# A change to a kernel

A Trainium2 kernel in Tile for eight cores. Each change is traced through the code before it is run; then its result is given, and at the end why.

## The inputs

From the reference program:

~~~python
D_MODEL = 1024
BATCH = 1
SEQ = 512
DEPTH = 1
LRU_WIDTH = 1024
LRU_HEADS = 16
LRU_HEAD_DIM = LRU_WIDTH // LRU_HEADS
LRU_CONV = 4
LRU_C = 8.0
HYENA_WIDTH = 1024
HYENA_ORDER = 2
HYENA_CONV = 3
FILTER_EMB = 33
FILTER_BANDS = (FILTER_EMB - 1) // 2
FILTER_HIDDEN = 64
DECAY_FAST = 0.3
DECAY_SLOW = 1.5
DECAY_TARGET = 1e-2
N_BRANCHES = 2
IN_COLS = 2 * LRU_WIDTH + (HYENA_ORDER + 1) * HYENA_WIDTH + N_BRANCHES * D_MODEL
N_EXPERTS = 16
CAPACITY_FACTOR = 2
D_FF_EXPERT = 2 * D_MODEL
EPS = 1e-6
kernel_name = "hybrid_rglru_hyena_ecmoe_encoder"
~~~

The reference program's inputs, by name, type and shape, before any split over the cores:

~~~text
x: bfloat16 [1, 512, 1024]
g_mix: bfloat16 [1, 1024]
w_in: bfloat16 [1, 1024, 7168]
conv_a_w: bfloat16 [1, 4, 1024]
conv_a_b: bfloat16 [1, 1024]
lru_w_r: bfloat16 [1, 2, 16, 64, 64]
lru_b_r: bfloat16 [1, 2, 1024]
lru_w_i: bfloat16 [1, 2, 16, 64, 64]
lru_b_i: bfloat16 [1, 2, 1024]
lru_lambda: bfloat16 [1, 2, 1024]
w_a_out: bfloat16 [1, 1024, 1024]
conv_b_w: bfloat16 [1, 3, 3072]
conv_b_b: bfloat16 [1, 3072]
filt_w1: bfloat16 [1, 33, 64]
filt_b1: bfloat16 [1, 64]
filt_w2: bfloat16 [1, 64, 64]
filt_b2: bfloat16 [1, 64]
filt_w3: bfloat16 [1, 64, 4096]
filt_freq: bfloat16 [1, 2, 64]
filt_bias: bfloat16 [1, 2, 1024]
w_b_out: bfloat16 [1, 1024, 1024]
w_o: bfloat16 [1, 1024, 1024]
g_ffn: bfloat16 [1, 1024]
w_router: bfloat16 [1, 1024, 16]
w_gate: bfloat16 [1, 16, 1024, 2048]
w_up: bfloat16 [1, 16, 1024, 2048]
w_down: bfloat16 [1, 16, 2048, 1024]
g_final: bfloat16 [1024]
~~~

## The kernel

This version passes the check below. Parts that the changes do not touch are left out, as marked.

~~~python
import math
import ml_dtypes
import numpy as np
import concourse.bass as bass
from concourse.libnrt import ArmIdentity, get_dma_mask_from_physical
from concourse import mybir
ALL = ("core_a", "core_b", "hbm")
BF = mybir.dt.bfloat16
FH = mybir.dt.float16
F32 = mybir.dt.float32
ACT = mybir.ActivationFunctionType
ALU = mybir.AluOpType
AX = mybir.AxisListType
EPS = 1e-6
SQ = 8.0
CONTIG = "R (a b) f -> S (R a) b f"
GROUPS = [list(range(8))]
XS = 64.0
DEPTH = 5
def input_shard_spec():
    return {
        "conv_a_w": (None, None, ALL),
        "conv_a_b": (None, ALL),
        "lru_w_r": (None, None, ALL, None, None),
        "lru_b_r": (None, None, ALL),
        "lru_w_i": (None, None, ALL, None, None),
        "lru_b_i": (None, None, ALL),
        "lru_lambda": (None, None, ALL),
        "filt_bias": (None, None, ALL),
        "w_a_out": (None, None, ALL),
        "w_b_out": (None, None, ALL),
        "w_o": (None, None, ALL),
        "w_gate": (None, ALL, None, None),
        "w_up": (None, ALL, None, None),
        "w_down": (None, ALL, None, None),
    }
def _consts():
    n = np.arange(512)
    ph = 2.0 * np.pi * (((2 * n[:, None] + 1) * (2 * n[None, :] + 1)) % 4096) / 4096.0
    dft = np.cos(ph).reshape(4, 128, 512).transpose(1, 0, 2).reshape(128, 2048).astype(np.float16)
    ident = np.eye(128).astype(np.float16)
    identx = (np.eye(128) * XS).astype(np.float16)
    identb = np.eye(128).astype(ml_dtypes.bfloat16)
    tri = (np.arange(128)[:, None] < np.arange(128)[None, :]).astype(np.float16)
    al = (np.pi * (2 * n + 1) / 2048.0).reshape(4, 128).T
    t = n.reshape(4, 128).T
    sgn = np.where(np.arange(128) % 2 == 0, 1.0, -1.0)[:, None]
    cf = np.concatenate(
        [np.cos(al) / 32.0, np.sin(al) / 32.0, -np.sin(al) / 32.0, -t / 511.0, sgn], 1
    ).astype(np.float32)
    cf2 = np.concatenate([np.eye(128), np.tile(np.arange(64)[None, :], (128, 1)), np.arange(128)[:, None] % 64], 1).astype(np.float32)
    tt = np.linspace(0.0, 1.0, 512)
    w = 2.0 * math.pi / 512 * n
    f = np.linspace(1e-4, 15, 16)
    z = np.concatenate([tt[:, None], np.cos(w[:, None] * f), -np.sin(w[:, None] * f)], 1)
    z = np.ascontiguousarray(np.concatenate([z, np.ones((512, 1))], 1).T).astype(np.float32)
    dl = np.abs(np.linspace(math.log(1e-2) / 1.5, math.log(1e-2) / 0.3, 1024)).astype(np.float32)
    dcy = np.concatenate([-tt[:, None] * dl[None, :], -(tt + 1.0 / 511)[:, None] * dl[None, :]], 0)
    dcy = np.exp(dcy).reshape(2, 4, 128, 8, 128).transpose(3, 2, 0, 1, 4).reshape(1024, 1024).astype(np.float16)
    return dict(
        dec=dcy, dft=dft, ident=ident, identb=identb, tri=tri, cf=cf, cf2=cf2, z=z, identx=identx
    )
def kernel(tc, ins, outs):
    nc = tc.nc
    out = outs[0]
    cd = {k: nc.inline_tensor(a, name=f"cst_{k}") for k, a in _consts().items()}
    pid = nc.sync.partition_id()
    pidv = nc.vector.partition_id()
    with (
        tc.sbuf_pool(name="big", bufs=1) as bigp,
        tc.sbuf_pool(name="cst", bufs=1) as cp,
        tc.psum_pool(name="ps", bufs=8) as pp,
    ):
        def ps(shape=(128, 512), dt=F32):
            return pp.tile(list(shape), dt, name="ps")
        def big(kb, shape, dt, name):
            return bigp.tile(list(shape), dt, name=name, offset=int(kb * 1024))
        def sm(shape, dt, name):
            return cp.tile(list(shape), dt, name=name)
        S, A, P = nc.sync, nc.scalar, nc.gpsimd
        V, T = nc.vector, nc.tensor
        ET = mybir.EngineType
        with tc.manual_schedule(engines={ET.PE, ET.Activation, ET.DVE, ET.Pool, ET.SP}):
            x_sb = big(0, [128, 4, 1024], BF, "x_sb")
            xv = ins["x"][0].rearrange("(t p) d -> p t d", p=128)
            ident = sm([128, 128], FH, "ident")
            identb = sm([128, 128], BF, "identb")
            zt = big(30, [34, 512], F32, "zt")
            w1b = sm([34, 64], BF, "w1b")
            w2b = sm([65, 64], BF, "w2b")
            fqb = sm([65, 2, 64], BF, "fqb")
            prA = sm([16, 128], BF, "prA")
            prB = sm([32, 128], BF, "prB")
            cf = sm([128, 17], F32, "cf")
            pre = sm([128, 1], F32, "pre")
            zero = sm([128, 512], FH, "zero")
            tri = sm([128, 128], FH, "tri")
            identx = sm([128, 128], FH, "identx")
            iota = sm([128, 64], FH, "iota")
            cf2 = sm([128, 193], F32, "cf2")
            gfin = sm([128, 2, 64], BF, "gfin")
            nhalf = sm([128, 4], F32, "nhalf")
            V.memset(pre[:], 0.0)
            V.memset(zero[:], 0.0)
            V.memset(prA[:], 0.0)
            V.memset(prB[:], 0.0)
            w_in = big(16, [128, 7, 8, 128], BF, "w_in")
            wv = ins["w_in"][0].rearrange("(k p) (g c) -> p k g c", p=128, c=1024)
            def load_win(g):
                S.dma_start(out=w_in[:, g], in_=wv[:, :, g, bass.ds(pid * 128, 128)])
            own = lambda ap3: ap3[:, :, bass.ds(pid * 128, 128)]
            def warm(n):
                d = ps()
                for _ in range(n):
                    T.matmul(d[:], zero[:, 0:128], zero[:], start=True, stop=True)
# ... lines 116 to 122 left out
            A.dma_start(out=w2b[0:64, :], in_=ins["filt_w2"][0])
            nc.scalar.activation(pre[:], pre[:], ACT.Sin)
            P.dma_start(out=fqb[:], in_=ins["filt_freq"][0:1].broadcast_to([65, 2, 64]))
            P.dma_start(out=w1b[0:33, :], in_=ins["filt_w1"][0])
# ... lines 127 to 135 left out
            S.dma_start(
                out=prB[9:18, :],
                in_=ins["conv_b_w"][0].rearrange("k (g c) -> (k g) c", c=1024)[:, bass.ds(pid * 128, 128)],
            )
            S.dma_start(
                out=prB[18:21, :],
                in_=ins["conv_b_b"][0].rearrange("(g c) -> g c", g=3)[:, bass.ds(pid * 128, 128)],
            )
            load_win(2)
# ... lines 145 to 151 left out
            dec = big(44, [128, 2, 4, 128], FH, "dec")
            S.dma_start(out=dec[:].rearrange("p d t c -> p (d t c)"), in_=cd["dec"][bass.ds(pid * 128, 128), :])
            dft = big(32, [128, 2, 4, 512], FH, "dft")
            S.dma_start(out=dft[:, 0].rearrange("p b c -> p (b c)"), in_=cd["dft"][:, :])
# ... lines 156 to 161 left out
            for tl, nm in ((wb, "w_b_out"), (wa, "w_a_out"), (wo, "w_o")):
                S.dma_start(out=tl[:], in_=ins[nm][0].rearrange("(p k) c -> p k c", p=128))
            S.dma_start(out=wr[:], in_=ins["w_router"][0, bass.ds(pid * 128, 128), :])
            S.dma_start(
                out=gfin[:],
                in_=ins["g_final"].rearrange("(h d) -> h d", h=2)[None, :, bass.ds(pid * 64, 64)].broadcast_to(
                    [128, 2, 64]
                ),
            )
            MAGIC = 12582912.0
# ... lines 172 to 175 left out
            def reduce_arg(l, mps):
                V.tensor_scalar(mv[l][:], mps[:], MAGIC, MAGIC, op0=ALU.add, op1=ALU.subtract)
                V.tensor_tensor(mu[l][:], mps[:], mv[l][:], op=ALU.subtract)
            warm(9)
# ... lines 180 to 193 left out
            )
            V.tensor_scalar(rs[:], ss[:], 1.0 / 1024, EPS, op0=ALU.mult, op1=ALU.add)
            P.tensor_tensor(rs[:], rs[:], nhalf[:], op=ALU.pow)
            for gi, nm in enumerate(("lru_w_r", "lru_w_i")):
# ... lines 198 to 203 left out
            V.scalar_tensor_tensor(w2[:], w2b[:], 1.0 / (2.0 * math.pi), fqb[:, 1], op0=ALU.mult, op1=ALU.mult)
            nc.scalar.activation(h1[0:64, :], mu[0][:], ACT.Sin, scale=6.283185)
            V.tensor_copy(pca[:], p_ps[:])
            tps = [ps((128, 2, 512), FH) for _ in range(4)]
# ... lines 208 to 219 left out
            for k in range(8):
                if k in (2, 5, 7):
                    nc.scalar.activation(xnT[:, k, :], tps[k // 2][:, k % 2], ACT.Copy, scale=pca[:, k : k + 1])
                else:
                    V.tensor_scalar(xnT[:, k, :], tps[k // 2][:, k % 2], pca[:, k : k + 1], None, op0=ALU.mult)
                if k == 1:
                    V.tensor_scalar(mv[1][:], mp1[:], MAGIC, MAGIC, op0=ALU.add, op1=ALU.subtract)
                if k == 4:
                    V.tensor_tensor(mu[1][:], mp1[:], mv[1][:], op=ALU.subtract)
                if k == 5:
                    nc.scalar.activation(h2[:, 0:512], mu[1][:], ACT.Sin, scale=6.283185)
            V.tensor_copy(pc[:], pb_ps[:])
            hs = sm([128, 2], F32, "hs")
            hs2 = sm([128, 2], F32, "hs2")
            nc.scalar.activation(hs[:], pca[:, 8:10], ACT.Softplus, scale=-1.0)
            axp = sm([128, 515], FH, "axp")
            P.memset(axp[:, 0:2], 0.0)
# ... lines 237 to 249 left out
            def proj(g):
                p = ps()
                for k in range(8):
                    T.matmul(p[:], w_in[:, g, k, :], xnT[:, k, :], start=(k == 0), stop=(k == 7))
                return p
            def convb_mm(i):
                p = ps()
                for k in range(3):
                    T.matmul(p[:], dg[:, 4 + 3 * k + i, :], hyp[:, i, k : k + 512], start=(k == 0), stop=(k == 2))
                return p
            def convb_out(i, p, dst):
                if i == 0:
                    nc.scalar.activation(dst, p[:], ACT.Identity, bias=pc[:, 18:19])
                else:
                    nc.scalar.activation(dst, p[:], ACT.Identity, bias=cb16[:, i : i + 1], scale=1.0 / 16)
            w3v = w3b[:].rearrange("h (n d) c -> h d n c", n=2)
            pq = big(48, [128, 2, 4, 256], FH, "pq")
            def fmm(t):
                fps = ps()
                fv = fps[:].rearrange("p (d n c) -> p d n c", d=2, n=2)
                for d in range(2):
                    T.matmul(fv[:, d], h2[:, t * 128 + d : t * 128 + d + 128], w3v[:, d], start=True, stop=True)
                return fv
            def fdve(t, fv):
                hd = big(52 + 2 * (t % 2), [128, 2, 2, 128], FH, "hd")
                V.tensor_tensor(hd[:], fv, dec[:, :, t, None, :].broadcast_to([128, 2, 2, 128]), op=ALU.mult)
                hdf = hd[:].rearrange("p d n c -> p d (n c)")
                if t == 0:
                    V.tensor_tensor(hdf[0:1, 0], hdf[0:1, 0], fb[:], op=ALU.add)
                V.tensor_tensor(pq[:, 0, t, :], hdf[:, 0], hdf[:, 1], op=ALU.add)
                V.tensor_tensor(pq[:, 1, t, :], hdf[:, 1], hdf[:, 0], op=ALU.subtract)
            def s_half(t):
                V.tensor_scalar(dft[:, 1, t, :], dft[:, 0, t, ::-1], cf[:, 16:17], None, op0=ALU.mult)
# ... lines 283 to 311 left out
            for k in range(4):
                T.matmul(p[:], dg[:, k, :], axp[:, k : k + 512], start=(k == 0), stop=(k == 3))
            nc.scalar.activation(xa[:], p[:], ACT.Identity, bias=pc[:, 4:5])
            kre = big(68, [128, 4, 256], FH, "kre")
            kim = big(70, [128, 4, 256], FH, "kim")
            def spec(f):
                kp = ps()
                for a in range(2):
                    for t in range(4):
                        T.matmul(
                            kp[:, a * 256 : a * 256 + 256],
                            dft[:, a, t, f * 128 : f * 128 + 128],
                            pq[:, a, t, :],
                            start=(t == 0),
                            stop=(t == 3),
                        )
                return kp
            def rot(f, kp):
                k1 = big(92 + 2 * (f % 2), [128, 512], F32, "k1")
                nc.scalar.activation(k1[:, 0:256], kp[:, 0:256], ACT.Copy, scale=cf[:, f : f + 1])
                nc.scalar.activation(k1[:, 256:512], kp[:, 0:256], ACT.Copy, scale=cf[:, 4 + f : 5 + f])
                V.scalar_tensor_tensor(
                    kre[:, f, :], kp[:, 256:512], cf[:, 8 + f : 9 + f], k1[:, 0:256], op0=ALU.mult, op1=ALU.add
                )
                V.scalar_tensor_tensor(
                    kim[:, f, :], kp[:, 256:512], cf[:, f : f + 1], k1[:, 256:512], op0=ALU.mult, op1=ALU.add
                )
            def tr_z(zc):
                tps = ps((128, 512), FH)
                for t in range(4):
                    T.transpose(tps[:, t * 128 : t * 128 + 128], zc[:, t * 128 : t * 128 + 128], ident[:])
                zT = big(85, [128, 512], FH, "zT")
                V.tensor_copy(zT[:], tps[:])
                return zT
# ... lines 346 to 358 left out
            def fwd_out(hf, up_):
                u16 = big(88 + hf, [128, 2, 2, 128], FH, "u16")
                nc.scalar.copy(u16[:].rearrange("p a f c -> p (a f c)"), up_[:])
                return u16
            def spec_mul(n, hf, u16):
                kr = kre[:, None, 2 * hf : 2 * hf + 2, n * 128 : n * 128 + 128].broadcast_to([128, 2, 2, 128])
                ki = kim[:, None, 2 * hf : 2 * hf + 2, n * 128 : n * 128 + 128].broadcast_to([128, 2, 2, 128])
                ta = big(52 + hf, [128, 2, 2, 128], FH, "ta")
                tb = big(54 + hf, [128, 2, 2, 128], FH, "tb")
                y2 = big(90 + hf, [128, 2, 2, 128], FH, "y2")
                V.tensor_tensor(ta[:], u16[:], kr, op=ALU.mult)
                V.tensor_tensor(tb[:], u16[:, ::-1], ki, op=ALU.mult)
                V.tensor_tensor(y2[:, 0], ta[:, 0], tb[:, 0], op=ALU.add)
                V.tensor_tensor(y2[:, 1], ta[:, 1], tb[:, 1], op=ALU.subtract)
                return y2
            def inv(yp, hf, y2):
                for a in range(2):
                    for f in range(2):
                        T.matmul(
                            yp[:],
                            y2[:, a, f, :],
                            dft[:, a, 2 * hf + f, :],
                            start=(hf == 0 and a == 0 and f == 0),
                            stop=(hf == 1 and a == 1 and f == 1),
                        )
            aa = big(56, [128, 2, 512], F32, "aa")
# ... lines 385 to 388 left out
            def gate_mm(d, gi):
                gp = ps()
                T.matmul(gp[:], lw[:, d, gi, :], xa[:], start=True, stop=True)
                return gp
            def gate_out(gp, d, gi):
                nc.scalar.activation(
                    (aa, ti)[gi][:, d, :], gp[:], ACT.Tanh, scale=0.5, bias=hb[:, 2 * gi + d : 2 * gi + d + 1]
                )
            zT = tr_z(z0)
# ... lines 398 to 424 left out
            for d in range(2):
                nc.scalar.activation(
                    om[:, d, :], aa[:, d, :], ACT.Exp, scale=hs2[:, d : d + 1], bias=hs2[:, d : d + 1]
                )
            V.tensor_scalar(ti[:], ti[:], 1.0, None, op0=ALU.add)
            z1 = big(81, [128, 512], FH, "z1")
            V.tensor_tensor(z1[:], yp[:], gx[:, 0, :], op=ALU.mult)
# ... lines 432 to 434 left out
            for d in range(2):
                nc.scalar.activation(
                    aa[:, d, :], aa[:, d, :], ACT.Exp, scale=hs[:, d : d + 1], bias=hs[:, d : d + 1]
                )
            V.tensor_scalar(om[:], om[:], 1.0, None, op0=ALU.min)
            u0 = fwd(0, zT)
            u1 = fwd(1, zT)
            nc.scalar.copy(hyp[:, 2, 1:513], pp4[:])
            nc.scalar.activation(om16[:], om[:], ACT.Sqrt, scale=-0.25 / 256, bias=quart[:])
            V.memset(om16[:, 0, 0:1], 0.5 / 16)
            V.memset(om16[:, 1, 511:512], 0.5 / 16)
# ... lines 446 to 449 left out
            V.tensor_tensor(ti[:], ti[:], om16[:], op=ALU.mult)
            V.tensor_tensor_scan(hsc[:, 0, :], aa[:, 0, :], ti[:, 0, :], 0.0, op0=ALU.mult, op1=ALU.add)
            y2a = spec_mul(1, 0, u16a)
            y2b = spec_mul(1, 1, u16b)
            convb_out(2, p, gx[:, 1, :])
            nc.scalar.activation(gel[:], pp1[:], ACT.Gelu_apprx_tanh)
            V.tensor_tensor_scan(
                hsc[:, 1, ::-1], aa[:, 1, ::-1], ti[:, 1, ::-1], 0.0, op0=ALU.mult, op1=ALU.add
            )
            pp5 = proj(5)
# ... lines 460 to 462 left out
            ua = big(83, [128, 512], FH, "ua")
            V.tensor_tensor(ua[:], hsc[:, 0, :], hsc[:, 1, :], op=ALU.add)
            V.tensor_tensor(ua[:], ua[:], gel[:], op=ALU.mult)
            ub = big(82, [128, 512], FH, "ub")
            ub_done = V.scalar_tensor_tensor(
                ub[:], yp[:], 1.0 / XS, gx[:, 1, :], op0=ALU.mult, op1=ALU.mult
            )
            nc.scalar.activation(gab[:, 0, :], pp5[:], ACT.Tanh, scale=0.5)
            pp6 = proj(6)
            nc.scalar.activation(gab[:, 1, :], pp6[:], ACT.Tanh, scale=0.5)
            V.tensor_scalar(gab[:], gab[:], 0.5, 0.5, op0=ALU.mult, op1=ALU.add)
            xo = sm([128, 4, 128], FH, "xo")
            xoT = sm([128, 512], FH, "xoT")
            V.tensor_scalar(xo[:], x_sb[:, :, bass.ds(pidv * 128, 128)], 1.0 / XS, None, op0=ALU.mult)
            tps = ps((128, 512), FH)
            for t in range(4):
# ... lines 479 to 491 left out
            V.tensor_scalar(wrf[:], wr[:], pg[:, bass.ds(pidv, 1)], None, op0=ALU.mult)
        def allgather_at(cc, sem, dst, src, pat="R p f -> S p R f"):
            sizes = {"b": 8} if "b" in pat else None
            return cc.remote_dma_broadcast_einops(dst, src, remote_sem=sem, repeat=pat, sizes=sizes)
        def allgather(dst, src, pat="R p f -> S p R f"):
            with tc.collective(replica_groups=GROUPS, shared_outs=[dst], sems=1) as cc:
                inc = allgather_at(cc, cc.sems[0], dst, src, pat)
                cc.wait_inc(cc.sems[0], inc, acquire=[dst])
        uaall = big(19 * 8, [128, 8, 512], FH, "uaall")
        uball = big(20 * 8, [128, 8, 512], FH, "uball")
# ... lines 502 to 511 left out
        def dep(d, on, why):
            tc.add_manual_dep(
                d.ins,
                on.ins.name,
                mybir.DependencyInfo(mybir.DependencyClass.Sync, mybir.DependencyReason.DATA),
                reason=why,
            )
        def load_q(n, after=None):
# ... lines 520 to 535 left out
                    dep(d, after, "keep the queues free for an exchange")
                if len(inflight) >= DEPTH:
                    dep(d, inflight[-DEPTH], "bound the weights in flight")
                inflight.append(d)
        load_q(32)
        with tc.collective(replica_groups=GROUPS, shared_outs=[uaall[:], uball[:]], sems=2) as cc:
            inc_a = allgather_at(cc, cc.sems[0], uaall[:], ua[:], CONTIG)
            inc_b = allgather_at(cc, cc.sems[1], uball[:], ub[:], CONTIG)
            cc.wait_inc(cc.sems[0], inc_a, acquire=[uaall[:]])
            cc.wait_inc(cc.sems[1], inc_b, acquire=[uball[:]])
        load_q(8, ub_done)
        mg = big(87, [128, 512], FH, "mg")
        def mix(w, g):
            yps = ps()
            for k in range(8):
                T.matmul(yps[:], w[:, k, :], g[:, k, :], start=(k == 0), stop=(k == 7))
            return yps
        def warm_on(src, n):
            d = ps()
            for _ in range(n):
                T.matmul(d[:], src[:, 0:128], src[:], start=True, stop=True)
        m1 = big(88, [128, 512], F32, "t1")
        m2 = big(90, [128, 512], F32, "t2")
        ya = mix(wa, uaall)
        V.scalar_tensor_tensor(m1[:], ya[:], 16.0 / XS, gab[:, 0, :], op0=ALU.mult, op1=ALU.mult)
        warm_on(ub, 1)
        yb = mix(wb, uball)
        V.tensor_tensor(m2[:], yb[:], gab[:, 1, :], op=ALU.mult)
        mg_done = V.tensor_tensor(mg[:], m1[:], m2[:], op=ALU.add)
        mgall = big(8, [128, 8, 512], FH, "mgall")
        allgather(mgall[:], mg[:], CONTIG)
        load_q(7, mg_done)
        warm_on(mg, 12)
        x1T = big(80, [128, 512], F32, "x1T")
        sqT = big(82, [128, 512], FH, "sqT")
        onesh = sm([128, 1], FH, "onesh")
        V.memset(onesh[:], 1.0)
        lg = sm([128, 68], F32, "lg")
        x1s = big(84, [128, 512], FH, "x1s")
        with tc.manual_schedule(engines={ET.PE}):
            xT = ps()
            for k in range(8):
                T.matmul(xT[:], wo[:, k, :], mgall[:, k, :], start=(k == 0), stop=False)
            T.matmul(xT[:], ident[:], xoT[:], start=False, stop=True)
            V.tensor_copy(x1T[:], xT[:])
            nc.scalar.activation(sqT[:], xT[:], ACT.Square, scale=SQ)
            xs = ps()
            lp = ps((128, 68))
            for t in range(4):
                o = xs[:, t * 128 : t * 128 + 128]
                for k in range(8):
                    T.matmul(o, mgall[:, k, t * 128 : t * 128 + 128], wo[:, k, :], start=(k == 0), stop=False)
                T.matmul(o, ident[:], xo[:, t, :], start=False, stop=True)
                if t == 0:
                    for q in range(4):
                        T.matmul(
                            lp[:, q * 17 : q * 17 + 16], x1T[:, q * 128 : q * 128 + 128], wrf[:], start=True, stop=True
                        )
                    for q in range(4):
                        T.matmul(
                            lp[:, q * 17 + 16 : q * 17 + 17], sqT[:, q * 128 : q * 128 + 128], onesh[:],
                            start=True, stop=True,
                        )
        lg_done = V.tensor_copy(lg[:], lp[:])
        lgall = big(85, [128, 8, 68], F32, "lgall")
        nc.scalar.copy(x1s[:], xs[:])
        x1all = big(24, [128, 8, 512], FH, "x1all")
        with tc.collective(replica_groups=GROUPS, shared_outs=[lgall[:], x1all[:]], sems=2) as cc:
            inc_a = allgather_at(cc, cc.sems[0], lgall[:], lg[:])
            inc_b = allgather_at(cc, cc.sems[1], x1all[:], x1s[:])
            cc.wait_inc(cc.sems[0], inc_a, acquire=[lgall[:]])
            cc.wait_inc(cc.sems[1], inc_b, acquire=[x1all[:]])
        load_q(21, lg_done)
        warm_on(x1s, 6)
        L = sm([128, 4, 17], F32, "L")
        V.tensor_reduce(
            L[:].rearrange("p t e -> p (t e)"), lgall[:].rearrange("p r f -> p f r"), axis=AX.X, op=ALU.add
        )
        rstd = sm([128, 4], F32, "rstd")
        V.tensor_scalar(rstd[:], L[:, :, 16], 1.0 / (1024 * SQ * SQ), EPS / (XS * XS), op0=ALU.mult, op1=ALU.add)
        P.tensor_tensor(rstd[:], rstd[:], nhalf[:], op=ALU.pow)
        lr = sm([128, 4, 16], F32, "lr")
        mx = sm([128, 4], F32, "mx")
        V.tensor_reduce(mx[:], L[:, :, 0:16], axis=AX.X, op=ALU.max)
        V.tensor_tensor(lr[:], L[:, :, 0:16], mx[:, :, None].broadcast_to([128, 4, 16]), op=ALU.subtract)
        V.tensor_tensor(lr[:], lr[:], rstd[:, :, None].broadcast_to([128, 4, 16]), op=ALU.mult)
        nc.scalar.activation(lr[:], lr[:], ACT.Exp)
        V.tensor_reduce(mx[:], lr[:], axis=AX.X, op=ALU.add)
        V.reciprocal(mx[:], mx[:])
        af = sm([128, 4, 2], F32, "af")
        V.tensor_tensor(
            af[:], lr[:, :, bass.ds(pidv * 2, 2)], mx[:, :, None].broadcast_to([128, 4, 2]), op=ALU.mult
        )
        bsb = [big(88 + 2 * e, [128, 512], F32, "bsb%d" % e) for e in range(2)]
        gt = [big(72 + 4 * e, [128, 4, 512], FH, "gt%d" % e) for e in range(2)]
        eq = [big(80 + e, [128, 4, 128], FH, "eq%d" % e) for e in range(2)]
        oh = [sm([128, 4, 64], FH, "oh%d" % e) for e in range(2)]
        xe = [sm([128, 8, 64], FH, "xe%d" % e) for e in range(2)]
        hT = sm([128, 2, 16, 64], BF, "hT")
        cnt = sm([128, 4, 2], F32, "cnt")
        cv = sm([128, 4, 4], FH, "cv")
        cvT = sm([4, 512], FH, "cvT")
        cvall = sm([48, 512], FH, "cvall")
        xr = sm([128, 2, 4, 64], FH, "xr")
        xb = x1all[:].rearrange("p r (t b c) -> p r b t c", t=4, b=2)
        def bcast(e):
            b = ps()
            for t in range(4):
                T.matmul(
                    b[:, t * 128 : t * 128 + 128],
                    af[:, t, e : e + 1].broadcast_to([128, 128]),
                    cf2[:, 0:128],
                    start=True,
                    stop=True,
                )
            return b
        def beats(e, js):
            for j in js:
                a = af[:, j, e : e + 1]
                if j > 0:
                    V.tensor_scalar(gt[e][:, j, 0 : 128 * j], bsb[e][:, 0 : 128 * j], a, None, op0=ALU.is_lt)
                if j < 3:
                    n1 = 128 * (j + 1)
                    V.tensor_scalar(gt[e][:, j, n1:], bsb[e][:, n1:], a, None, op0=ALU.is_le)
        def signs(e):
            for j in range(4):
                nc.scalar.activation(
                    eq[e][:, j], bsb[e][:, 128 * j : 128 * j + 128], ACT.Sign, scale=-1.0, bias=af[:, j, e : e + 1]
                )
        def diag(e):
            V.tensor_tensor(eq[e][:], eq[e][:], tri[:, None, :].broadcast_to([128, 4, 128]), op=ALU.add)
            V.tensor_scalar(eq[e][:], eq[e][:], 0.0, None, op0=ALU.is_gt)
        def count(e):
            cps = ps((128, 4))
            for t in range(4):
                others = [j for j in range(4) if j != t]
                for j in others:
                    T.matmul(
                        cps[:, t : t + 1], gt[e][:, j, t * 128 : t * 128 + 128], onesh[:],
                        start=(j == others[0]), stop=False,
                    )
                T.matmul(cps[:, t : t + 1], eq[e][:, t, :], onesh[:], start=False, stop=True)
            return cps
        def onehot(e, cps):
            V.tensor_copy(cnt[:, :, e], cps[:])
            for t in range(4):
                V.tensor_scalar(
                    oh[e][:, t, :], iota[:], cnt[:, t, e : e + 1], rstd[:, t : t + 1],
                    op0=ALU.is_equal, op1=ALU.mult,
                )
        def gather(e):
            gs = []
            for hf in range(2):
                g = ps((128, 256))
                for r4 in range(4):
                    for t in range(4):
                        T.matmul(
                            g[:, r4 * 64 : r4 * 64 + 64],
                            x1all[:, hf * 4 + r4, t * 128 : t * 128 + 128],
                            oh[e][:, t, :],
                            start=(t == 0),
                            stop=(t == 3),
                        )
                gs.append(g)
            return gs
        def evac(e, gs):
            for hf in range(2):
                V.tensor_tensor(
                    xe[e][:, 4 * hf : 4 * hf + 4, :],
                    gs[hf][:].rearrange("p (r c) -> p r c", r=4),
                    pg[:, 4 * hf : 4 * hf + 4, None].broadcast_to([128, 4, 64]),
                    op=ALU.mult,
                )
        def gate_up(e, j):
            pts = []
            for kind in ("g", "u"):
                pt = ps((128, 256))
                w = chunks[(kind, e, j)]
                for f in range(4):
                    for k in range(8):
                        T.matmul(
                            pt[:, f * 64 : f * 64 + 64], w[:, k, f * 128 : f * 128 + 128], xe[e][:, k, :],
                            start=(k == 0), stop=(k == 7),
                        )
                pts.append(pt)
            sg = big(92 + j % 2, [128, 256], F32, "sg")
            nc.scalar.activation(sg[:], pts[0][:], ACT.Silu)
            return sg, pts[1]
        def hidden(e, j, sg, up_):
            V.tensor_tensor(
                hT[:, e, 4 * j : 4 * j + 4, :].rearrange("p f c -> p (f c)"), sg[:], up_[:], op=ALU.mult
            )
        def combine_mm(r):
            rows = []
            for base in (0, 32):
                b = ps()
                for e in range(2):
                    k = base + 2 * r + e
                    T.matmul(
                        b[e * 64 : e * 64 + 64, :],
                        ident[base : base + 16, k : k + 1].broadcast_to([16, 64]),
                        cvall[base : base + 16, :],
                        start=True,
                        stop=True,
                    )
                rows.append(b)
            return rows
        def combine_weights(r, rows):
            gate = big(94 + r % 2, [128, 512], FH, "gate")
            nc.scalar.copy(gate[:], rows[1][:])
            V.scalar_tensor_tensor(
                pall[:, r, :], rows[0][:], cf2[:, 192:193], gate[:], op0=ALU.is_equal, op1=ALU.mult
            )
        with tc.manual_schedule(engines={ET.PE, ET.DVE, ET.Activation}):
            b0 = bcast(0)
            nc.scalar.copy(bsb[0][:], b0[:])
            b1 = bcast(1)
            warm_on(x1s, 7)
            signs(0)
            nc.scalar.copy(bsb[1][:], b1[:])
            beats(0, range(4))
            diag(0)
            c0 = count(0)
            signs(1)
            beats(1, (0, 1))
            onehot(0, c0)
            warm_on(x1s, 3)
            g0 = gather(0)
            beats(1, (2,))
            evac(0, g0)
            beats(1, (3,))
            diag(1)
            load_q(28)
            s0 = gate_up(0, 0)
            c1 = count(1)
            onehot(1, c1)
            hidden(0, 0, *s0)
            s1 = gate_up(0, 1)
            g1 = gather(1)
            for h in range(2):
                V.tensor_copy(
                    xr[:, h],
                    xb[:, bass.ds(4 * h + ((pidv & 6) >> 1), 1), bass.ds(pidv & 1, 1)].rearrange(
                        "p r b t c -> p (r b t) c"
                    ),
                )
            V.tensor_copy(cv[:, :, 0:2], cnt[:])
            V.tensor_copy(cv[:, :, 2:4], af[:])
            hidden(0, 1, *s1)
            evac(1, g1)
            tps = ps((4, 512), FH)
            for t in range(4):
                T.transpose(tps[:, t * 128 : t * 128 + 128], cv[:, t, :], ident[:])
            nc.scalar.copy(cvT[:], tps[:])
            with tc.collective(replica_groups=GROUPS, shared_outs=[cvall[:]], sems=2) as cc:
                incs = [
                    allgather_at(
                        cc, cc.sems[q], cvall[32 * q : 32 * q + 16], cvT[2 * q : 2 * q + 2], "R p f -> S (R p) f"
                    )
                    for q in range(2)
                ]
                for q in range(2):
                    cc.wait_inc(cc.sems[q], incs[q], acquire=[cvall[32 * q : 32 * q + 16]])
            for j in (2, 3):
                hidden(0, j, *gate_up(0, j))
            pall = big(24, [128, 8, 512], FH, "pall")
            for j in range(4):
                sj = gate_up(1, j)
                rows = [combine_mm(r) for r in (2 * j, 2 * j + 1)]
                hidden(1, j, *sj)
                for r in (0, 1):
                    combine_weights(2 * j + r, rows[r])
        ye = big(78, [128, 1024], BF, "ye")
        yeall = sm([128, 2, 8, 64], BF, "yeall")
        yo = sm([128, 264], F32, "yo")
        yoh = yo[:, 0:256].bitcast(FH)
        st = yo[:, 256:264].rearrange("p (h t) -> p h t", h=2)
        yoall = big(56, [128, 8, 264], F32, "yoall")
        yout = big(80, [128, 4, 1024], BF, "yout")
        epsb = sm([128, 1], F32, "epsb")
        V.memset(epsb[:], EPS / (XS * XS))
        fo = []
        for h in range(2):
            fs = []
            for a in range(2):
                f = ps((128, 128))
                T.matmul(
                    f[:], identx[:], xr[:, h, 2 * a : 2 * a + 2].rearrange("p t c -> p (t c)"), start=True, stop=False
                )
                fs.append(f)
            fo.append(fs)
        dm = ps()
        def filler(n):
            for _ in range(n):
                T.matmul(dm[:], zero[:, 0:128], zero[:], start=True, stop=True)
        def down(yps, h, q, e, jj, c0=0, cw=512):
            T.matmul(
                yps[e * 64 : e * 64 + 64, 0:cw],
                hT[:, e, 8 * q + jj, :],
                chunks[("d", e, h, q)][:, jj, c0 : c0 + cw],
                start=(q == 0 and jj == 0),
                stop=(q == 1 and jj == 7),
            )
        def combine(h):
            for a in range(2):
                f = fo[h][a]
                for t in (2 * a, 2 * a + 1):
                    for r in range(8):
                        T.matmul(
                            f[:, (t % 2) * 64 : (t % 2) * 64 + 64],
                            pall[:, r, t * 128 : t * 128 + 128],
                            yeall[:, h, r, :],
                            start=False,
                            stop=(t % 2 == 1 and r == 7),
                        )
                sq = big(88 + 2 * h + a, [128, 128], FH, "sq")
                nc.scalar.activation(sq[:], f[:], ACT.Square, scale=1.0 / XS)
                if h == 0 and a == 0:
                    nc.scalar.activation(pre[:], sq[:, 0:1], ACT.Sqrt, scale=0.0, bias=epsb[:, 0:1])
                V.scalar_tensor_tensor(
                    yoh[:, 256 * h + 128 * a : 256 * h + 128 * a + 128].rearrange("p (t c) -> p t c", t=2),
                    f[:].rearrange("p (t c) -> p t c", t=2),
                    1.0 / XS,
                    gfin[:, h, None, :].broadcast_to([128, 2, 64]),
                    op0=ALU.mult,
                    op1=ALU.mult,
                )
                V.tensor_reduce(
                    st[:, h, 2 * a : 2 * a + 2], sq[:].rearrange("p (t c) -> p t c", t=2), axis=AX.X, op=ALU.add
                )
        with tc.manual_schedule(engines={ET.PE}):
            y0 = ps()
            for q in range(2):
                for jj in range(8):
                    for e in range(2):
                        down(y0, 0, q, e, jj)
            V.tensor_copy(ye[:, 0:512], y0[:])
            ya, yb = ps((128, 256)), ps((128, 256))
            for jj in range(8):
                for y, c0 in ((ya, 0), (yb, 256)):
                    for e in range(2):
                        down(y, 1, 0, e, jj, c0, 256)
            for jj in range(6):
                for y, c0 in ((ya, 0), (yb, 256)):
                    for e in range(2):
                        down(y, 1, 1, e, jj, c0, 256)
            filler(2)
            for y, c0 in ((ya, 0), (yb, 256)):
                for jj in (6, 7):
                    for e in range(2):
                        down(y, 1, 1, e, jj, c0, 256)
            nc.scalar.copy(ye[:, 512:768], ya[:])
            V.tensor_copy(ye[:, 768:1024], yb[:])
            with tc.collective(replica_groups=GROUPS, shared_outs=[yeall[:]], sems=2) as cc:
                incs = [
                    cc.remote_dma_broadcast_einops(
                        yeall[:, h], ye[:, 512 * h : 512 * h + 512], remote_sem=cc.sems[h],
                        rearrange="R p (S f) -> S p R f", sizes={"f": 64},
                    )
                    for h in range(2)
                ]
                for h in range(2):
                    cc.wait_inc(cc.sems[h], incs[h], acquire=[yeall[:, h]])
            filler(2)
            combine(0)
            filler(2)
            combine(1)
        P.memset(yoall[:], 0.0)
        with tc.collective(replica_groups=GROUPS, shared_outs=[yoall[:]], sems=1) as cc:
            for arm in tc.SwitchCoreId([ET.Pool], n=128):
                rank = arm.logical % 8
                me = int(arm) % 128
                root = next(
                    k for k in range(128) if ArmIdentity(k, n=128).logical == arm.logical - rank
                )
                to = ArmIdentity(root, n=128).pa
                cc.remote_dma(
                    yoall[:, rank, :],
                    yo[:],
                    remote_sem=cc.sems[0],
                    pid=to.pnc,
                    routing_id=to.rid,
                    dma_engine_mask=get_dma_mask_from_physical(me, root),
                )
                if rank == 0:
                    peers = [k for k in range(128) if ArmIdentity(k, n=128).logical // 8 == arm.logical // 8]
                    total = sum(bin(get_dma_mask_from_physical(k, root)).count("1") for k in peers)
                    cc.wait_inc(cc.sems[0], total, acquire=[yoall[:]])
        fr = sm([128, 4], F32, "fr")
        V.tensor_reduce(
            fr[:],
            yoall[:, :, 256:264].rearrange("p r (h t) -> p t r h", h=2),
            axis=AX.XY,
            op=ALU.add,
        )
        nc.scalar.activation(fr[:], fr[:], ACT.Sqrt, scale=1.0 / 1024, bias=epsb[:, 0:1])
        V.reciprocal(fr[:], fr[:])
        for t in range(4):
            V.tensor_scalar(
                yout[:, t].rearrange("p (h r c) -> p r h c", h=2, r=8),
                yoall[:, :, 0:256].bitcast(FH).rearrange("p r (h t c) -> p r h t c", h=2, t=4)[:, :, :, t],
                fr[:, t : t + 1],
                None,
                op0=ALU.mult,
            )
            (S, A)[t % 2].dma_start(out=out[0].rearrange("(t p) d -> p t d", p=128)[:, t], in_=yout[:, t])
~~~

## The check

Each version is built for the chip and then run in the instruction-level simulator with its race detector on. The run must end, and the outputs must be finite and agree with the reference within bounds. A version can fail by a data race, a semaphore race, a deadlock, NaN or inf, wrong values, a read of memory that it has not written, or a refusal by the build. The simulator fills memory that was never written with NaN and refuses most reads of bytes that still belong to an earlier tile. Tile gives a tile its slot at its first write; tiles of one tag take their slots in the order in which the code first writes them, while other ready work may be reordered; a deadlock over slots is found when the kernel is built.

## Change 1, to the kernel above

~~~diff
--- before.py
+++ after.py
@@ -2,7 +2,6 @@
 import ml_dtypes
 import numpy as np
 import concourse.bass as bass
-from concourse.libnrt import ArmIdentity, get_dma_mask_from_physical
 from concourse import mybir
 ALL = ("core_a", "core_b", "hbm")
 BF = mybir.dt.bfloat16
@@ -638,6 +637,8 @@
         cvall = sm([48, 512], FH, "cvall")
         xr = sm([128, 2, 4, 64], FH, "xr")
         xb = x1all[:].rearrange("p r (t b c) -> p r b t c", t=4, b=2)
+        epsb = sm([128, 1], F32, "epsb")
+        V.memset(epsb[:], EPS / (XS * XS))
         def bcast(e):
             b = ps()
             for t in range(4):
@@ -740,9 +741,11 @@
                     )
                 rows.append(b)
             return rows
+        gate_last = []
         def combine_weights(r, rows):
             gate = big(94 + r % 2, [128, 512], FH, "gate")
             nc.scalar.copy(gate[:], rows[1][:])
+            gate_last[:] = [gate]
             V.scalar_tensor_tensor(
                 pall[:, r, :], rows[0][:], cf2[:, 192:193], gate[:], op0=ALU.is_equal, op1=ALU.mult
             )
@@ -805,15 +808,12 @@
                 hidden(1, j, *sj)
                 for r in (0, 1):
                     combine_weights(2 * j + r, rows[r])
+            nc.scalar.activation(pre[:], gate_last[0][:, 0:1], ACT.Sqrt, scale=0.0, bias=epsb[:, 0:1])
         ye = big(78, [128, 1024], BF, "ye")
         yeall = sm([128, 2, 8, 64], BF, "yeall")
-        yo = sm([128, 264], F32, "yo")
-        yoh = yo[:, 0:256].bitcast(FH)
-        st = yo[:, 256:264].rearrange("p (h t) -> p h t", h=2)
-        yoall = big(56, [128, 8, 264], F32, "yoall")
+        yo = [[sm([128, 66], F32, "yo%d%d" % (h, a)) for a in range(2)] for h in range(2)]
+        yoall = [[big(56 + 4.25 * h + 2.125 * a, [128, 8, 66], F32, "yoall%d%d" % (h, a)) for a in range(2)] for h in range(2)]
         yout = big(80, [128, 4, 1024], BF, "yout")
-        epsb = sm([128, 1], F32, "epsb")
-        V.memset(epsb[:], EPS / (XS * XS))
         fo = []
         for h in range(2):
             fs = []
@@ -850,10 +850,8 @@
                         )
                 sq = big(88 + 2 * h + a, [128, 128], FH, "sq")
                 nc.scalar.activation(sq[:], f[:], ACT.Square, scale=1.0 / XS)
-                if h == 0 and a == 0:
-                    nc.scalar.activation(pre[:], sq[:, 0:1], ACT.Sqrt, scale=0.0, bias=epsb[:, 0:1])
                 V.scalar_tensor_tensor(
-                    yoh[:, 256 * h + 128 * a : 256 * h + 128 * a + 128].rearrange("p (t c) -> p t c", t=2),
+                    yo[h][a][:, 0:64].bitcast(FH).rearrange("p (t c) -> p t c", t=2),
                     f[:].rearrange("p (t c) -> p t c", t=2),
                     1.0 / XS,
                     gfin[:, h, None, :].broadcast_to([128, 2, 64]),
@@ -861,7 +859,7 @@
                     op1=ALU.mult,
                 )
                 V.tensor_reduce(
-                    st[:, h, 2 * a : 2 * a + 2], sq[:].rearrange("p (t c) -> p t c", t=2), axis=AX.X, op=ALU.add
+                    yo[h][a][:, 64:66], sq[:].rearrange("p (t c) -> p t c", t=2), axis=AX.X, op=ALU.add
                 )
         with tc.manual_schedule(engines={ET.PE}):
             y0 = ps()
@@ -900,42 +898,32 @@
             combine(0)
             filler(2)
             combine(1)
-        P.memset(yoall[:], 0.0)
-        with tc.collective(replica_groups=GROUPS, shared_outs=[yoall[:]], sems=1) as cc:
-            for arm in tc.SwitchCoreId([ET.Pool], n=128):
-                rank = arm.logical % 8
-                me = int(arm) % 128
-                root = next(
-                    k for k in range(128) if ArmIdentity(k, n=128).logical == arm.logical - rank
-                )
-                to = ArmIdentity(root, n=128).pa
-                cc.remote_dma(
-                    yoall[:, rank, :],
-                    yo[:],
-                    remote_sem=cc.sems[0],
-                    pid=to.pnc,
-                    routing_id=to.rid,
-                    dma_engine_mask=get_dma_mask_from_physical(me, root),
-                )
-                if rank == 0:
-                    peers = [k for k in range(128) if ArmIdentity(k, n=128).logical // 8 == arm.logical // 8]
-                    total = sum(bin(get_dma_mask_from_physical(k, root)).count("1") for k in peers)
-                    cc.wait_inc(cc.sems[0], total, acquire=[yoall[:]])
-        fr = sm([128, 4], F32, "fr")
-        V.tensor_reduce(
-            fr[:],
-            yoall[:, :, 256:264].rearrange("p r (h t) -> p t r h", h=2),
-            axis=AX.XY,
-            op=ALU.add,
-        )
-        nc.scalar.activation(fr[:], fr[:], ACT.Sqrt, scale=1.0 / 1024, bias=epsb[:, 0:1])
-        V.reciprocal(fr[:], fr[:])
-        for t in range(4):
-            V.tensor_scalar(
-                yout[:, t].rearrange("p (h r c) -> p r h c", h=2, r=8),
-                yoall[:, :, 0:256].bitcast(FH).rearrange("p r (h t c) -> p r h t c", h=2, t=4)[:, :, :, t],
-                fr[:, t : t + 1],
-                None,
-                op0=ALU.mult,
-            )
-            (S, A)[t % 2].dma_start(out=out[0].rearrange("(t p) d -> p t d", p=128)[:, t], in_=yout[:, t])
+        flat = [yoall[h][a][:] for h in range(2) for a in range(2)]
+        with tc.collective(replica_groups=GROUPS, shared_outs=flat, sems=4) as cc:
+            incs = [
+                allgather_at(cc, cc.sems[2 * h + a], yoall[h][a][:], yo[h][a][:]) for h in range(2) for a in range(2)
+            ]
+            for i in range(4):
+                cc.wait_inc(cc.sems[i], incs[i], acquire=[flat[i]])
+        for a in range(2):
+            fr = sm([128, 2], F32, "fr%d" % a)
+            f2 = sm([128, 2, 2], F32, "f2%d" % a)
+            for h in range(2):
+                V.tensor_reduce(
+                    f2[:, h], yoall[h][a][:, :, 64:66].rearrange("p r t -> p t r"), axis=AX.X, op=ALU.add
+                )
+            V.tensor_tensor(fr[:], f2[:, 0], f2[:, 1], op=ALU.add)
+            nc.scalar.activation(fr[:], fr[:], ACT.Sqrt, scale=1.0 / 1024, bias=epsb[:, 0:1])
+            V.reciprocal(fr[:], fr[:])
+            for t in range(2):
+                for h in range(2):
+                    V.tensor_scalar(
+                        yout[:, 2 * a + t, 512 * h : 512 * h + 512].rearrange("p (r c) -> p r c", r=8),
+                        yoall[h][a][:, :, 0:64].bitcast(FH).rearrange("p r (t c) -> p r t c", t=2)[:, :, t],
+                        fr[:, t : t + 1],
+                        None,
+                        op0=ALU.mult,
+                    )
+                (S, A)[t % 2].dma_start(
+                    out=out[0].rearrange("(t p) d -> p t d", p=128)[:, 2 * a + t], in_=yout[:, 2 * a + t]
+                )
~~~

### Trace

1. Hunks in order.
 - The import of `ArmIdentity` and `get_dma_mask_from_physical` goes.
 - `epsb` and its memset move up, beside `xb`.
 - `combine_weights` records its `gate` tile in `gate_last`.
 - After the combine-weights loop an ACT Sqrt reads `gate_last[0][:, 0:1]` into `pre`; the Sqrt after the first `sq` goes.
 - `yo` becomes four `[128, 66]` F32 tiles, and `yoall` four `[128, 8, 66]` F32 tiles at 56, 58.125, 60.25 and 62.375 KiB.
 - `combine` writes into `yo[h][a]`.
 - The memset of `yoall`, the send to a root and the core switch go; one collective with four semaphores broadcasts all four pieces to all eight cores.
 - The final normalization runs per `a`, with `fr%d` and `f2%d`.

2. Imports. The two removed names occur only in the removed `SwitchCoreId` block among the printed lines. Nothing printed needs them afterwards.

3. `epsb`. Is it written before its new first read? `V.memset(epsb[:], EPS / (XS * XS))` now stands ahead of the `manual_schedule` block that holds the new activation. The later reader, `bias=epsb[:, 0:1]` in the final Sqrt, uses the same tile. The memset has no inputs, so nothing that the ACT block produces can hold it back. Tile orders the DVE write before the ACT read. The value is unchanged.

4. The preloading Sqrt. Which tile does `gate_last[0]` hold? The loop runs j = 0: r = 0, 1; j = 1: r = 2, 3; up to j = 3: r = 6, 7. After r = 7 the list holds the gate at 94 + 7 % 2 = 95 KiB, 512 × 2 = 1 KiB, so 95..96. It was written by `nc.scalar.copy(gate[:], rows[1][:])` over all 128 partitions, and `rows[1]` has both halves written, by e = 0 at partitions 0..63 and e = 1 at 64..127. Does a later tile take 95 KiB before the read? `sg` ends at 94, `sq` sits at 88..91, `ye` at 78..80, `yout` at 80..88. None does, and no further `gate` is allocated. The read extends the life of this tile by one instruction with no waiter behind it.

 Value: 0.0 × finite fp16 + EPS/4096, whose square root is finite. `pre` is scratch. On ACT the neighbours are the gate copy before and the evacuation of `ye` after. A copy on the same engine does not by itself make its result visible to the next instruction, but this is a tracked read after write on a tile, and Tile generates the semaphore.

5. `yo` pieces. `yo[h][a][:, 0:64].bitcast(FH)` is [128, 128] fp16, split as t = 2, c = 64: [128, 2, 64]. The input `f` is [128, 128] split likewise, and the gfin broadcast is [128, 2, 64]. Shapes agree. The reduction writes `[:, 64:66]`, [128, 2] in F32, from `sq` as [128, 2, 64] over X. Together columns 0..65 are all written, so the broadcast of `yo[h][a][:]` reads no unwritten byte. The scalar_tensor_tensor has one PSUM input, which the PSUM rule of the Trainium skill allows.

6. Placement of `yoall`. One piece is 8 × 66 × 4 = 2112 bytes. Starts: 57344, 59520, 61696, 63872. Ends: 59456, 61632, 63808, 65984. Each end is below the next start, so pieces are disjoint. The old tile covered 57344..65792; the new end is 192 bytes further, at 64.44 KiB. Which tile lies there? The weight slots are in the partly left out `load_q`; a chunk that `gate_up` or `down` reads is [128, 8, 512] BF, 8 KiB, and the old tile already reached past 64 KiB. The last weight reads are in the `down` calls, ahead of `combine`, whose results this exchange sends. `kre` at 68 KiB and `gt` at 72 are not reached. A later chunk in that range would be a tracked tile released after those matmuls.

7. Small pool: `yo` stays 1056 bytes in total as 4 × 264, with padding a little more; `fr` and `f2` add 48 bytes against 16 removed. The growth is tiny, and the full total cannot be formed.

8. Removed memset. Did it protect anything still needed? Formerly only the root received, so seven cores would have read unwritten memory without it. Now `"R p f -> S p R f"` delivers every rank's [128, 66] to `yoall[h][a][:, R, :]` on every core. R = 0 fills floats 0..65 of a row, R = 3 fills 198..263, R = 7 fills 462..527; 528 is the row length. All bytes are covered by senders.

 Could a peer write before this core has released the chunk at 56 KiB? All four pieces are named in `shared_outs=flat`, the form in which `mgall` and `x1all` also land in reused space. The Tile notes say that a collective's ready signals are what peers wait for. The first write of each piece is thus the collective itself, with its release dependencies behind it.

9. Semaphores. The comprehension gives (0,0) sem 0, (0,1) sem 1, (1,0) sem 2, (1,1) sem 3. `flat` has the same order, and `incs[i]` is waited on `cc.sems[i]` acquiring `flat[i]`. Each semaphore carries only its own piece, so increments of piece 1 cannot satisfy the wait for piece 0. The removed wait, for `total` on the root, covered a tile that no longer exists. Every core waits for all four.

10. Hang? Every core issues four broadcasts and waits after them; no `cc.wait_inc` precedes a send. Sources depend on `combine(0)` and `combine(1)`, which depend on `yeall`, already exchanged. Nothing in `combine` depends on this collective. The removed Pool memset leaves no dangling dependency.

11. Final arithmetic. a = 0, h = 0: `yoall[0][0][:, :, 64:66]` as p t r is [128, 2, 8]; X reduction gives [128, 2] into `f2[:, 0]`. h = 1 fills `f2[:, 1]`. The add covers 8 ranks and both halves, as the old XY reduction did for t = 0, 1. a = 1 covers t = 2, 3. The scale and bias of the Sqrt are the same, and all are F32.

12. Output indices. `[:, :, 0:64].bitcast(FH)` is [128, 8, 128], row pitch 132 fp16; taking t gives [128, 8, 64]. The destination `yout[:, 2a+t, 512h : 512h+512]` as (r c) puts rank r at 512h + 64r, equal to the old `(h r c)`. For a = 1, t = 1, h = 1, r = 7: row block 3, columns 960..1023. Is row 2a+t complete before its store? Both h writes precede the `dma_start` and are tracked. The four stores cover blocks 0, 1, 2, 3 once each. `fr[:, t : t + 1]` with t in 0..1 stays inside [128, 2].

13. Weighing. The riskiest new access is the remote write into the reused 56..64.44 KiB region with no local memset. `shared_outs=flat` and the per-piece `cc.wait_inc(..., acquire=[flat[i]])` close it. Residual doubt lies with the unseen chunk slots and with four semaphores in one collective, on which the Trainium skill does not say. No fault followed from the printed lines; the forecast is a pass.

Verdict before the run: it passes the check (chance of passing: 88 in 100).

### Result

The version passed the check.

## Why change 1 passed

A near version deadlocked:

~~~text
concourse.bass_interp.DeadlockException: Deadlock detected!
Tile yoall10_1820 (needed by I-2029, InstRemoteDMABroadcastHostgenTriggerAnt from kernel.py::902) is waiting for a slot of tag 'offset=61440 bytes=2112 bufs=1 align_bytes=32' of pool 'big' (bufs=1); live tiles on the bytes of that tag's free slots: yoall01_1819.
If tiles on the same bytes must be live at the same time, give one of them other bytes, for example with offset= or a larger ring window.
Core 0, ins I-2031, InstRemoteDMABroadcastHostgenTriggerAnt from kernel.py::494 deadlocked waiting for instruction I-2029, InstRemoteDMABroadcastHostgenTriggerAnt from kernel.py::902 to complete in instruction I-2031
[cut]
~~~

From that version to this one:

~~~diff
--- before.py
+++ after.py
@@ -813,5 +813,5 @@
         yeall = sm([128, 2, 8, 64], BF, "yeall")
         yo = [[sm([128, 66], F32, "yo%d%d" % (h, a)) for a in range(2)] for h in range(2)]
-        yoall = [[big(56 + 4 * h + 2.25 * a, [128, 8, 66], F32, "yoall%d%d" % (h, a)) for a in range(2)] for h in range(2)]
+        yoall = [[big(56 + 4.25 * h + 2.125 * a, [128, 8, 66], F32, "yoall%d%d" % (h, a)) for a in range(2)] for h in range(2)]
         yout = big(80, [128, 4, 1024], BF, "yout")
         fo = []
~~~

The four receive tiles must be live together: `shared_outs=flat` takes them into one collective, and the final sums read all of them. Each holds 8 × 66 × 4 = 2112 bytes. With `big(56 + 4.25 * h + 2.125 * a, ...)` the starts are 57344, 59520, 61696 and 63872, and the ends 59456, 61632, 63808 and 65984. A 64-byte gap follows each of the first three, so no piece needs another's bytes.

The near version had `56 + 4 * h + 2.25 * a`, with starts 57344, 59648, 61440 and 63744. There `yoall[0][1]` ran to 61760 while `yoall[1][0]` began at 61440: 320 shared bytes. The message names this pair. `yoall10_1820` waits for the slot at `offset=61440 bytes=2112`, and the live tile there is `yoall01_1819`. That tile stays live for its part of the same collective and for later reads, so its bytes cannot be freed before the `yoall10` broadcast goes out, and Tile found the deadlock at build. The rule, that tiles live at the same time need other bytes, comes from the message.

The rest holds: each piece has its own semaphore, `incs[i]` goes with `flat[i]`, and all eight ranks fill every row, so the removed `P.memset(yoall[:], 0.0)` has nothing left to cover. The old single `yoall` of 8448 bytes had no pieces to overlap.

The trace in hindsight. Step 6 decided it: it listed the four starts and ends and found "each end is below the next start", exactly the property the near version lacks. The recount agrees: 2112 bytes a piece, the end at 65984, 192 bytes past the old 65792, 48 bytes of new `fr` and `f2`, row length 528 floats.

Step 6 also rested on left-out lines for the weight chunks of `load_q`, and step 8 on the ready signals and release dependencies behind the reused region. The pass settles both for the build and the simulator, along with the doubt about four semaphores in one collective. A run on the chip was not run.

To carry over. When one tile with a fixed offset is split into pieces that a single collective holds live together, compute each piece's start and end in bytes and check that every pair is disjoint, not only the outer bounds.
